# A change to a kernel

A Trainium2 kernel in Tile. Each change is traced through the code before it is run; then its result is given, and at the end why.

## The inputs

From the reference program:

~~~python
D_MODEL = 1024
BATCH = 1
SEQ = 256
DEPTH = 2
F32 = jnp.float32
GRID_W = 64
CTX_LEN = 256
EPS = 1e-6
LRU_WIDTH = D_MODEL // 2
LRU_BLOCKS = 8
LRU_BLOCK = LRU_WIDTH // LRU_BLOCKS
LRU_C = 8.0
CONV_W = 4
CONV_PAD = (2, 1)
GLA_HEADS = 4
GLA_DK = 64
GLA_DV = 128
GLA_KEY = GLA_HEADS * GLA_DK
GLA_VAL = GLA_HEADS * GLA_DV
GLA_RANK = 16
GLA_TAU = 16.0
GLA_CHUNK = 64
MIX_WIDTH = LRU_WIDTH + GLA_VAL
EVEN_SPLITS = (LRU_WIDTH, LRU_WIDTH, GLA_KEY, GLA_KEY, GLA_VAL, GLA_VAL, GLA_RANK, GLA_RANK)
EVEN_IN = sum(EVEN_SPLITS)
ATT_HEADS = 8
KV_HEADS = 2
Q_PER_KV = ATT_HEADS // KV_HEADS
HEAD_DIM = 128
ROPE_THETA = 10000.0
Q_BLOCK = 128
QKV_SPLITS = (ATT_HEADS * HEAD_DIM, KV_HEADS * HEAD_DIM, KV_HEADS * HEAD_DIM)
QKV_WIDTH = sum(QKV_SPLITS)
N_GROUPS = 4
EXPERTS_PER_GROUP = 4
N_EXPERTS = N_GROUPS * EXPERTS_PER_GROUP
EXPERT_HIDDEN = 512
TOP_K = 2
kernel_name = "hybrid_rglru_gla_gqa_hmoe_dit"
~~~

The reference program's inputs, by name, type and shape:

~~~text
x: float32 [1, 256, 1024]
c: float32 [1, 1024]
ctx: float32 [1, 256, 1024]
c_ctx: float32 [1024]
norm1: float32 [2, 1024]
norm2: float32 [2, 1024]
w_ada: float32 [2, 1024, 6144]
b_ada: float32 [2, 6144]
ev_w_in: float32 [1, 1024, 2592]
ev_conv_w: float32 [1, 4, 512]
ev_conv_b: float32 [1, 512]
ev_lru_wa: float32 [1, 2, 8, 64, 64]
ev_lru_ba: float32 [1, 2, 512]
ev_lru_wi: float32 [1, 2, 8, 64, 64]
ev_lru_bi: float32 [1, 2, 512]
ev_lru_lam: float32 [1, 2, 512]
ev_gla_wg: float32 [1, 2, 16, 256]
ev_gla_bg: float32 [1, 2, 256]
ev_gla_norm: float32 [1, 128]
ev_w_out: float32 [1, 1024, 1024]
od_w_qkv: float32 [1, 1024, 1536]
od_q_norm: float32 [1, 128]
od_k_norm: float32 [1, 128]
od_w_o: float32 [1, 1024, 1024]
moe_wg: float32 [2, 1024, 4]
moe_bg: float32 [2, 4]
moe_we: float32 [2, 1024, 16]
moe_be: float32 [2, 16]
moe_w1: float32 [2, 16, 1024, 512]
moe_w3: float32 [2, 16, 1024, 512]
moe_w2: float32 [2, 16, 512, 1024]
~~~

## The kernel

This version passes the check below. Parts that the changes do not touch are left out, as marked.

~~~python
from contextlib import ExitStack
import numpy as np
import concourse.bass as bass
import concourse.tile as tile
from concourse import mybir
from concourse._compat import with_exitstack
from concourse.masks import make_identity
F32 = mybir.dt.float32
F32R = mybir.dt.float32r
BF16 = mybir.dt.bfloat16
I32 = mybir.dt.int32
AF = mybir.ActivationFunctionType
# ... lines 13 to 16 left out
P = 128
# ... lines 18 to 20 left out
EPS = 1e-6
NE = 16
NU = 12
BIG = 8
SEQ = (0, 8, 1, 2, 9, 3, 4, 10, 5, 6, 7, 11)
# ... lines 26 to 92 left out
ZY = 1
# ... lines 94 to 113 left out
        self.tc, self.engine, self.on = tc, engine, False
# ... lines 115 to 123 left out
def backbone(ctx, tc, I, out):
# ... lines 125 to 128 left out
        for e, nm in ((act, "a"), (dve, "d"), (pool, "g"), (pe, "p"), (sp, "s")):
            e.on = nm in names
    const = ctx.enter_context(tc.tile_pool(name="const", bufs=1))
    rt = ctx.enter_context(tc.tile_pool(name="rt", bufs=1))
    raw_p = ctx.enter_context(tc.tile_pool(name="raw", bufs=N_RAW))
    split_p = ctx.enter_context(tc.tile_pool(name="split", bufs=N_SPLIT))
    acc_p = ctx.enter_context(tc.tile_pool(name="acc", bufs=N_ACC, space=PSUM))
    aux_p = ctx.enter_context(tc.tile_pool(name="aux", bufs=3, space=PSUM))
    ada_p = ctx.enter_context(tc.tile_pool(name="ada", bufs=1, space=PSUM))
    dram = ctx.enter_context(tc.tile_pool(name="dram", bufs=1, space=DRAM))
    def acc():
        return acc_p.tile([P, 512], F32, tag="acc", name="acc")
# ... lines 141 to 143 left out
    slots = [(split_p, ("hi", "lo"))] * N_ADA + [(raw_p, "raw")] * N_RAW
# ... lines 145 to 181 left out
                r = Pair(*(pl.tile([P, 1024], F32R, tag=t, name="raw").bitcast(F32) for t in tag))
# ... lines 183 to 190 left out
                r = pl.tile([P, 2048], F32, tag=tag, name="raw")
# ... lines 192 to 277 left out
        where.update((key, n) for n, (key, _) in enumerate(order))
# ... lines 279 to 301 left out
    ident = const.tile([P, P], F32, name="ident")
# ... lines 303 to 313 left out
    act.activation(ce, cv, AF.Exp, scale=-1.0)
# ... lines 315 to 323 left out
    def rsqrt(dst, ssum, n, scale):
        v = const.tile([P, n], F32, tag="rs_v", name="rs_v", bufs=3)
        dve.tensor_scalar(v, ssum, scale, EPS, op0=ALU.mult, op1=ALU.add)
        rsqrt_of(dst, v, n)
    def rsqrt_of(dst, v, n):
        t = const.tile([P, n], F32, tag="rs_t", name="rs_t", bufs=3)
        pool.tensor_tensor(dst, v, half_neg[:, 0:n], op=ALU.pow)
        dve.tensor_tensor(t, dst, dst, op=ALU.mult)
        dve.scalar_tensor_tensor(t, t, -0.5, v, op0=ALU.mult, op1=ALU.mult)
        dve.scalar_tensor_tensor(dst, t, 1.5, dst, op0=ALU.add, op1=ALU.mult)
# ... lines 334 to 336 left out
            ada_ps["ps"] = ada_p.tile([P, 512], F32, tag="ada", name="ada")
        ps, b = ada_ps["ps"], 3 * l + j
# ... lines 339 to 351 left out
        for _ in range(min(n, len(ada_todo))):
# ... lines 353 to 362 left out
            ad0_ps[n] = ada_p.tile([P, 512], F32, tag="ada", name="ad0")
# ... lines 364 to 371 left out
        ps = []
# ... lines 373 to 386 left out
        ps = aux()
# ... lines 388 to 433 left out
    def split(src, on_act=True):
        hi = split_p.tile([P, 1024], F32R, tag="hi", name="whi")
        lo = split_p.tile([P, 1024], F32R, tag="lo", name="wlo")
# ... lines 437 to 454 left out
        pe.matmul(ps, a[0], b[0], start=first, stop=False)
        pe.matmul(ps, a[0], b[1], start=False, stop=False)
        pe.matmul(ps, a[1], b[0], start=False, stop=last)
# ... lines 458 to 466 left out
    def unit_cols(name, b, hT, done, tokens_still, tiles=range(4), halves=(0, 1), after=None, on_act=True,
# ... lines 468 to 470 left out
        if by_tile:
            parts = []
            for h in halves:
                raw = feed((name, b, h))
# ... lines 475 to 486 left out
        for n, h in enumerate(halves):
            raw = feed((name, b, h))
# ... lines 489 to 506 left out
    def norm_T(hp, wide):
        ss = hp.tile([P, 4], F32, name="ss1")
        rs = hp.tile([P, 4], F32, name="rs1")
# ... lines 510 to 516 left out
            jk = split_p.tile([P, D], F32R, tag="hi", name="jk")
# ... lines 518 to 527 left out
        ps, rows = aux(), tmp("rows")
# ... lines 529 to 558 left out
    def first_unit(hT, parts, done):
# ... lines 560 to 566 left out
            x, y = raws[n // 2][:, n % 2 * 1024:(n % 2 + 1) * 1024], split_p.tile([P, 1024], F32R, tag="hi", name="whi")
# ... lines 568 to 570 left out
            y = split_p.tile([P, 1024], F32R, tag="lo", name="wlo")
# ... lines 572 to 590 left out
        x, hi = weights_hi(0)
# ... lines 592 to 594 left out
        for n in range(3):
# ... lines 596 to 600 left out
            x, hi = weights_hi(n + 1)
# ... lines 602 to 670 left out
        for nm, m, c, b in (("A2", n2, 0, 3 * l + 2), ("B2", mod[l], 2, 3 * l + 1)):
# ... lines 672 to 679 left out
        ps = aux()
# ... lines 681 to 684 left out
        ps = aux()
# ... lines 686 to 696 left out
    def route(l, NT, tmp, stream, h2_of, router):
# ... lines 698 to 700 left out
        pl = ada_p.tile([P, 512], F32, tag="ada", name="pl") if l else acc()
# ... lines 702 to 776 left out
        def scale(t):
            rss[t] = rt.tile([P, 1], F32, tag=f"r2{t}", name="r2")
            rsqrt_of(rss[t], ssq[:, t0 + t, 1:2], 1)
        def tile_(t, late=False):
            i = stream(t)
            if l:
                for h in range(2):
                    sl = slice(h * 512, (h + 1) * 512)
                    x = xres[:, t0 + t, sl].rearrange("q (p k) -> q p k", k=4)
                    hi, lo = (v[:, t, sl].rearrange("q (k p) -> q p k", k=4) for v in h2_of(t))
# ... lines 787 to 814 left out
        R.tile, R.logits, R.scale, R.halves_0 = tile_, both, scale, halves_0
        R.finish = lambda early=None: route_end(R, l, NT, early)
        return R
    def route_end(R, l, NT, early=None):
# ... lines 819 to 857 left out
        def units(counts):
            cf, rank, cap = (rt.tile([P, NE], F32, tag=nm, name=nm) for nm in ("cf", "rank", "cap"))
            R.unit, R.half = (rt.tile([P, NE], F32, name=nm) for nm in ("unit", "half"))
            big = square_of(aux()[:, 0:NE * NE])
            dve.tensor_tensor(cf, counts, cfb, op=ALU.add)
            ci, cj = (cf.unsqueeze(d).to_broadcast([P, NE, NE]) for d in (2, 1))
            dve.tensor_tensor(big, cj, ci, op=ALU.is_gt)
            dve.tensor_reduce(rank, big, axis=AX.X, op=ALU.add)
            dve.tensor_scalar(cap, rank, float(BIG), None, op0=ALU.is_ge)
            dve.tensor_scalar(R.half, rank, float(BIG + 4), None, op0=ALU.is_ge)
            dve.tensor_scalar(cap, cap, -float(P // 2), float(P), op0=ALU.mult, op1=ALU.add)
            dve.scalar_tensor_tensor(R.unit, R.half, -4.0, rank, op0=ALU.mult, op1=ALU.add)
            R.rank = rank
            return cap
        def experts():
            big, of = square_of(aux()[:, 0:NE * NE]), rt.tile([P, NE], F32, tag="of", name="of")
# ... lines 874 to 914 left out
            small = split_p.tile([P, 1024], F32R, tag="hi", name="oh").bitcast(BF16)
# ... lines 916 to 962 left out
        def prepare(room=None):
# ... lines 964 to 970 left out
            if l == 0:
                at = R.Mf.rearrange("p t g e -> p t (g e)")
                dve.tensor_tensor(at, pos, cap.unsqueeze(1).to_broadcast([P, NT, NE]), op=ALU.subtract)
            for k in range(2):
# ... lines 975 to 977 left out
                row = rt.tile([P, NT], F32, tag=f"dst{k}", name=f"dst{k}")
                dve.tensor_scalar(row, tid[:, 0:NT], float(k * NTK), None, op0=ALU.add)
                w_ = row, wq[k].rearrange("p t o -> p (t o)"), tid[:, 0:NT]
                for n, x in zip((1, 2, 0), w_):
                    dve.tensor_tensor(v[:, :, n, :], M[k], x.unsqueeze(2).to_broadcast([P, NT, NE]), op=ALU.mult)
                R.vals.append(v)
        def tables(base, nm):
            ps, ne = aux(), R.vals[0].shape[3]
            for n in range(2 * NT):
                t, k = n // 2, n % 2
                oh = rt.tile([P, P], F32, tag="oh", name="oh", bufs=N_OH)
                dve.tensor_scalar(oh, iota, float(base), R.pk[k][:, t, :], op0=ALU.add, op1=ALU.is_equal)
                pe.matmul(ps[:, 0:3 * ne], oh, R.vals[k][:, t].rearrange("p a e -> p (a e)"),
                          start=(n == 0), stop=(n == 2 * NT - 1))
            w = rt.tile([P, ne], F32, tag=nm + "w", name=nm + "w")
            ix = rt.tile([P, 2 * ne], I32, tag=nm + "i", name=nm + "i")
            far = rt.tile([P, 2 * ne], F32, tag=nm + "f", name=nm + "f")
# ... lines 995 to 1002 left out
    def gather(l, dst, idx):
        n = h2d[l].shape[0]
        pool.indirect_dma_start(out=dst, out_offset=None, in_=h2d[l],
# ... lines 1006 to 1011 left out
    def spare(l, wk, d4, e, jx, jw, nb=2, c2=None):
# ... lines 1013 to 1021 left out
        for hf in range(2):
            ps = aux()
            for kk in range(4):
                k = 4 * hf + kk
                pe.transpose(ps[:, kk * P:(kk + 1) * P], xg[:, k * P:(k + 1) * P], ident)
            if c2 is None:
                act.activation(xT[:, hf * 512:(hf + 1) * 512], ps, AF.Copy)
# ... lines 1029 to 1034 left out
        for m in range(4):
            ps = aux()
            for n, w in enumerate((I["w1"], I["w3"])):
# ... lines 1038 to 1049 left out
            sl = wk.tile([P, 512], F32, tag="sl", name="slv", bufs=nb)
            act.activation(sl[:, 0:P], ps[:, 0:P], AF.Silu)
            dve.tensor_tensor(he[:, m, :], sl[:, 0:P], ps[:, P:2 * P], op=ALU.mult)
        ps = aux()
        for k in range(4):
            pe.transpose(ps[:, k * P:(k + 1) * P], he[:, k, :], ident)
        hT = wk.tile([P, 512], F32, tag="sl", name="hTv", bufs=nb)
        act.activation(hT, ps, AF.Copy)
        y = d4("yv")
        for m in range(4):
            wt = d4("wv")
            src = I["w2"][l, bass.ds(e, 1)].rearrange("o (k p) n -> (o p) k n", p=P)
# ... lines 1062 to 1066 left out
            act.activation(y[:, m * 256:(m + 1) * 256], ps[:, 0:256], AF.Copy, scale=cw)
        scatter(l, ci[:, 1:2], y)
    pa = ExitStack()
    hp = pa.enter_context(tc.tile_pool(name="hp", bufs=1))
    tp = pa.enter_context(tc.tile_pool(name="tp", bufs=N_TMP0))
    wp = pa.enter_context(tc.tile_pool(name="wp", bufs=N_WIDE))
    raw2_p = ctx.enter_context(tc.tile_pool(name="raw2", bufs=N_RAW2, side="right", reuse_waits="tile"))
    def tmp(name="t"):
        return tp.tile([P, 512], F32, tag="t", name=name)
    def wide(name="w"):
        if name in IN_B.split():
            return raw2_p.tile([P, 2048], F32, tag="raw", name=name).rearrange("p (m n) -> p m n", m=4)
        return wp.tile([P, 4, 512], F32, tag="w", name=name)
    pcol = hp.tile([P, 4, 12], F32, name="pcol")
    sp.dma_start(pcol, I["pcol"])
    for t in range(4):
        src = I["ctx"] if t < 2 else I["x"]
        sp.dma_start(xres[:, t, :], src[(t % 2) * P:(t % 2 + 1) * P, :])
    hb = hp.tile([P, 4, 4], F32, name="hb")
    dve.tensor_scalar(hb, pcol[:, :, 5:9], 0.5, None, op0=ALU.mult)
# ... lines 1087 to 1089 left out
    act.activation(e_, e_, AF.Exp, scale=-1.0)
# ... lines 1091 to 1104 left out
    slots += [(raw2_p, "raw")] * N_RAW2
# ... lines 1106 to 1108 left out
    def take_xa(m, ps):
        act.activation(xa[:, m, :], ps, AF.Copy)
# ... lines 1111 to 1117 left out
    def lru(d):
        th, a, b, q = (wide(n + str(d)) for n in ("th", "a", "b", "q"))
        for m in range(4):
            blk = slice(m * P, (m + 1) * P)
# ... lines 1122 to 1124 left out
            act.activation(th[:, m, :], pr, AF.Tanh, scale=0.5, bias=hb[:, m, d:d + 1])
            act.activation(b[:, m, :], pi, AF.Tanh, scale=0.5, bias=hb[:, m, 2 + d:3 + d])
            act.activation(a[:, m, :], th[:, m, :], AF.Exp, scale=nsp4[:, m, d:d + 1], bias=nsp4[:, m, d:d + 1])
            act.activation(th[:, m, :], th[:, m, :], AF.Tanh, scale=sp4[:, m, d:d + 1], bias=sp4[:, m, d:d + 1])
# ... lines 1129 to 1131 left out
        act.activation(q, q, AF.Sqrt, scale=0.25)
        for m in range(4):
# ... lines 1134 to 1137 left out
            else:
                for s, init in ((0, 0.0), (256, h[:, 0:1])):
                    sl = slice(s, s + 256)
# ... lines 1141 to 1148 left out
    sp.dma_start(gbc, I["gbc"])
    gnb = hp.tile([P, P], F32, name="gnb")
    sp.dma_start(gnb, I["gnb"])
    msk = hp.tile([P, 2, P], I32, name="msk")
    sp.dma_start(msk, I["gmask"])
    wlr = hp.tile([P, KD, 32], F32, name="wlr")
    sp.dma_start(wlr, I["w_lr"])
    wg4 = tmp("wg4")
    sp.dma_start(wg4, I["wg4"])
    lru(0)
    z_todo = list(range(8))
    def zeros(at):
# ... lines 1161 to 1165 left out
        for _ in range(n):
            i = z_todo.pop(0)
            (act, pool)[Z_Q].dma_start(yd[0][i * P:(i + 1) * P, :].rearrange("p (c n) -> p c n", n=512),
                                       zero.unsqueeze(1).to_broadcast([P, 2, 512]))
    zeros(0)
    qk = wide("qk")
    def take_qk(m, ps):
        with tc.high_priority():
            act.activation(qk[:, m, :], ps, AF.Copy)
    pin("qk")
# ... lines 1176 to 1185 left out
    act.activation(lrp, plr, AF.Copy)
    az, mz = wide("az"), wide("mz")
    for n in range(4):
# ... lines 1189 to 1191 left out
        bias = gbc[:, d, ct:ct + 1]
        act.activation(az[:, n, :], pz, AF.Abs, bias=bias)
        dve.tensor_scalar(mz[:, n, :], pz, bias, 0.0, op0=ALU.add, op1=ALU.min)
    act.activation(az, az, AF.Exp, scale=-1.0)
    act.activation(az, az, AF.Ln, bias=1.0)
# ... lines 1197 to 1201 left out
    for n in range(4):
        r = slice(None) if n < 2 else slice(None, None, -1)
        dve.tensor_tensor(mz[:, n, :], mz[:, n, :], az[:, n, :], op=ALU.subtract)
# ... lines 1205 to 1208 left out
    for d in range(2):
        dd = slice(2 * d, 2 * d + 2)
        g4 = g[:, dd, :].rearrange("p n (c i) -> p (n c) i", i=CH)
        last = g4[:, :, CH - 1:CH] if d == 0 else g4[:, :, 0:1]
        dve.tensor_tensor(kd[:, dd, :].rearrange("p n (c i) -> p (n c) i", i=CH), g4,
                          last.to_broadcast([P, 16, CH]), op=ALU.subtract)
        act.activation(kd[:, dd, :], kd[:, dd, :], AF.Exp, scale=-1.0 / 16)
        act.activation(dec[:, dd, :], last.rearrange("p (n c) o -> p n (c o)", n=2), AF.Exp, scale=1.0 / 16)
        dve.tensor_tensor(kd[:, dd, :], kd[:, dd, :], qk[:, 2:4, :], op=ALU.mult)
        act.activation(kg[:, dd, :], g[:, dd, :], AF.Exp, scale=-1.0 / 16)
        pool.tensor_tensor(kg[:, dd, :], kg[:, dd, :], qk[:, 2:4, :], op=ALU.mult)
        act.activation(qg[:, dd, :], g[:, dd, :], AF.Exp, scale=1.0 / 16)
        dve.scalar_tensor_tensor(qg[:, dd, :], qg[:, dd, :], 0.125, qk[:, 0:2, :], op0=ALU.mult, op1=ALU.mult)
    zeros(1)
    vt = wide("v")
    def take_v(m, ps):
        with tc.high_priority():
            act.activation(vt[:, m, :], ps, AF.Copy)
# ... lines 1227 to 1230 left out
    for n in range(4):
        ps = aux()
        for t in range(4):
            pe.transpose(ps[:, t * P:(t + 1) * P], kd[:, n, t * P:(t + 1) * P], ident)
        act.activation(kdT[:, n, :], ps, AF.Copy)
    S = {}
    for d in range(2):
        seq = list(range(8)) if d == 0 else [3, 2, 1, 0, 7, 6, 5, 4]
        for ct in range(2):
            n4 = 2 * d + ct
            dsb = [aux(), aux()]
            for c in seq[:-1]:
                pr, t = c % 2, c // 2
                row = slice(pr * CH, (pr + 1) * CH)
# ... lines 1245 to 1262 left out
    def take_r(m, ps):
        th = sg[:, m, :]
        act.activation(th, ps, AF.Tanh, scale=0.5)
        dve.scalar_tensor_tensor(th, th, 1.0, ps, op0=ALU.add, op1=ALU.mult)
        th3 = th.rearrange("p (h e) -> p h e", h=4)
        dve.scalar_tensor_tensor(th3, th3, 0.5, gnb.unsqueeze(1).to_broadcast([P, 4, P]),
# ... lines 1269 to 1275 left out
    half = [slice(pr * CH, (pr + 1) * CH) for pr in range(2)]
    for tpr in range(2):
        at = {}
        for d in range(2):
            ps = [aux(), aux()]
            for ti in range(2):
                tok = slice((2 * tpr + ti) * P, (2 * tpr + ti + 1) * P)
# ... lines 1283 to 1293 left out
            for pr in range(2):
# ... lines 1295 to 1297 left out
                if not G_HALF:
                    dve.copy_predicated(av, msk[:, d:d + 1, :].to_broadcast([P, 4, P]), pv)
                else:
                    for cp, hc in enumerate(half):
                        dve.copy_predicated(av[hc, :, hc], msk[hc, d:d + 1, hc].to_broadcast([CH, 4, CH]),
# ... lines 1303 to 1305 left out
        ps = [aux(), aux()]
        for ti in range(2):
            t = 2 * tpr + ti
            for ct in range(2):
                reg = slice((2 * ti + ct) * P, (2 * ti + ct + 1) * P)
# ... lines 1311 to 1323 left out
        for pr in range(2):
            o, jk = ob[:, 2 * tpr + pr, :], tmp("jk")
            act.activation(o, ps[pr], AF.Copy)
            for ti in range(2):
                for ct in range(2):
                    reg = slice((2 * ti + ct) * P, (2 * ti + ct + 1) * P)
                    n = (2 * tpr + ti) * 4 + 2 * ct + pr
                    act.activation(jk[:, 0:P], o[:, reg], AF.Square, accum_out=oss[:, n:n + 1])
    rsqrt(ors, oss, 16, 1.0 / P)
# ... lines 1333 to 1335 left out
    for t in range(4):
        for h in range(4):
            n = 4 * t + h
            ct, pr = h // 2, h % 2
            reg = slice((2 * (t % 2) + ct) * P, (2 * (t % 2) + ct + 1) * P)
            hs_ = slice(h * P, (h + 1) * P)
            dve.scalar_tensor_tensor(yb[:, t, hs_], ob[:, 2 * (t // 2) + pr, reg], ors[:, n:n + 1],
                                     sg[:, t, hs_], op0=ALU.mult, op1=ALU.mult)
# ... lines 1344 to 1347 left out
    def take_ga(m, ps):
        x2, x3 = tmp("ga2"), tmp("ga3")
        act.activation(x2, ps, AF.Square)
        dve.tensor_scalar(x2, x2, 0.044715, 1.0, op0=ALU.mult, op1=ALU.add)
        dve.tensor_tensor(x3, x2, ps, op=ALU.mult)
        act.activation(x3, x3, AF.Tanh, scale=GELU_C)
        dve.scalar_tensor_tensor(x3, x3, 1.0, ps, op0=ALU.add, op1=ALU.mult)
        dve.scalar_tensor_tensor(ya[:, m, :], x3, 0.5, ya[:, m, :], op0=ALU.mult, op1=ALU.mult)
    unit_cols("w_in", 4, hT, take_ga, False, after=ada_in)
    for b in range(4):
        ps = aux()
        for t in range(4):
            pe.transpose(ps[:, t * P:(t + 1) * P], yb[:, t, b * P:(b + 1) * P], ident)
        act.activation(mhi[:, 4 + b, :], ps, AF.Copy)
        dve.tensor_tensor(mlo[:, 4 + b, :], ps, mhi[:, 4 + b, :].bitcast(F32), op=ALU.subtract)
    for m in range(4):
        act.activation(mhi[:, m, :], ya[:, m, :], AF.Copy)
        dve.tensor_tensor(mlo[:, m, :], ya[:, m, :], mhi[:, m, :].bitcast(F32), op=ALU.subtract)
    pin("mix")
    load_router()
    for t in range(4):
        src = I["ctx"] if t < 2 else I["x"]
# ... lines 1370 to 1384 left out
    for n in range(2):
        def add_res(t, ps, n=n):
            y = tmp("y")
            sl = slice(n * 512, (n + 1) * 512)
# ... lines 1389 to 1391 left out
            if n == 1:
                if t == LATE_T:
                    late_h2[0](1)
                R.scale(t)
# ... lines 1396 to 1409 left out
    if N_SP0:
        more_slots(split_p, N_SP0, ("hi", "lo"))
# ... lines 1412 to 1416 left out
    xh_p = ctx.enter_context(tc.tile_pool(name="xh", bufs=2, reuse_waits="tile"))
    parts_p = pm.enter_context(tc.tile_pool(name="parts", bufs=N_PARTS, reuse_waits="tile"))
# ... lines 1419 to 1423 left out
    xg01 = parts_p.tile([P, 2048], F32, tag="raw", name="xg01")
    act.activation(xg01.rearrange("p (n s) -> p n s", s=P), iota.unsqueeze(1).to_broadcast([P, 16, P]), AF.Copy, scale=0.0)
    xs, hs = {}, {}
# ... lines 1427 to 1454 left out
    def prep_x(i):
        xg = xgs.pop(i)
        two = SEQ[i] >= BIG
        xh = xh_p.tile([P, KD, P], F32 if two else F32R, tag="xh", name="xf" if two else "xh")
        xl = None if two else xh_p.tile([P, KD, P], F32R, tag="xl", name="xl")
        for hf in range(2):
            ps = aux()
            for kk in range(4):
                k = 4 * hf + kk
                pe.transpose(ps[:, kk * P:(kk + 1) * P], xg[:, k * P:(k + 1) * P], ident)
            a = xh[:, 4 * hf:4 * hf + 4, :].rearrange("p k n -> p (k n)")
            act.activation(a, ps, AF.Copy)
            if not two:
                b = xl[:, 4 * hf:4 * hf + 4, :].rearrange("p k n -> p (k n)")
                dve.tensor_tensor(b, ps, a.bitcast(F32), op=ALU.subtract)
        xs[i] = xh, xl
    def halves(ps, lhsT, raws, sl, first, last):
        for o in range(2):
            c = slice(o * (P // 2), (o + 1) * (P // 2))
# ... lines 1474 to 1491 left out
    def hidden(i, n, h):
        if h == 0:
            hs[i, n] = acc()
        xh, xl = xs[i]
        if SEQ[i] >= BIG:
            raws = [feed((n, 0, i, o, h)) for o in range(2)]
            for kk in range(4):
                k = 4 * h + kk
                halves(hs[i, n], xh[:, k, :], raws, slice(kk * 512, (kk + 1) * 512), k == 0, k == KD - 1)
            return
        for q, wh, wl in quarters(i, n, h):
            for kk in range(2):
                k = 4 * h + 2 * q + kk
                mm3(hs[i, n], (xh[:, k, :], xl[:, k, :]), [x[:, kk * 512:(kk + 1) * 512] for x in (wh, wl)],
# ... lines 1506 to 1509 left out
    def last_tokens(i):
        u = slice(SEQ[i], SEQ[i] + 1)
# ... lines 1512 to 1520 left out
    def turn_last(i):
        ps = aux()
        for t in range(4):
            pe.transpose(ps[:, t * P:(t + 1) * P], last_ow[:, (i - NU + N_LAST) * 512 + t * P:][:, 0:P], ident)
        act.activation(back[i - NU], ps, AF.Copy)
# ... lines 1526 to 1550 left out
    if CAP:
        state["cap"] = where["w_qkv", 2, 0] + CAP - 1 - KA0
    def get_parts():
        state["cap"] = len(order)
        for t in F_ORDER:
            if t < N_PARTS:
                pt = parts_p.tile([P, 2048], F32, tag="raw", name="pt")
                parts[t] = fetch_moe(0, {"ya": pt[:, 0:D], "yb": pt[:, D:2 * D]}.get, t, 4)
            else:
                parts[t] = fetch_moe(0, d4, t, 4)
    def merge(t):
        ya, yb = parts[t]
        dve.tensor_tensor(ya, ya, yb, op=ALU.add)
        for n in range(2):
            sl = slice(n * 512, (n + 1) * 512)
# ... lines 1566 to 1569 left out
    state["lo"] = dve
    for e in range(NU):
        two = SEQ[e] >= BIG
# ... lines 1573 to 1577 left out
        sl = wk.tile([P, 512], F32, tag="sl", name="sl")
        act.activation(sl, hs[e, 0], AF.Silu)
# ... lines 1580 to 1582 left out
        with high_if(HE):
            dve.tensor_tensor(he.rearrange("q k p -> q p k"), sl.rearrange("q (p k) -> q p k", k=4),
                              hs[e, 1].rearrange("q (p k) -> q p k", k=4), op=ALU.mult)
        if e + 1 < NU:
            hidden(e + 1, 0, 0)
        ps = aux()
        for k in range(4):
            pe.transpose(ps[:, k * P:(k + 1) * P], he[:, k, :], ident)
        hh = wk.tile([P, 512], F32 if two else F32R, tag="hh", name="hf" if two else "hh")
        if not two:
            hl = wk.tile([P, 512], F32R, tag="hl", name="hl")
        with high_if(HE):
            act.activation(hh, ps, AF.Copy)
            if not two:
                dve.tensor_tensor(hl, ps, hh.bitcast(F32), op=ALU.subtract)
# ... lines 1598 to 1602 left out
        py = [acc(), acc()]
        for h in range(2):
            if two:
                raws = [feed((2, 0, e, o, h)) for o in range(2)]
                for n in range(2):
                    for kk in range(2):
                        k = 2 * h + kk
                        halves(py[n], hh[:, k * P:(k + 1) * P], raws,
                               slice(kk * D + n * 512, kk * D + (n + 1) * 512), k == 0, k == 3)
            else:
                for q, wh, wl in quarters(e, 2, h):
                    k = 2 * h + q
                    ks = slice(k * P, (k + 1) * P)
                    for n in range(2):
                        ws = slice(n * 512, (n + 1) * 512)
# ... lines 1618 to 1632 left out
        if e >= NU - N_LAST:
            yh, yl = last_y[e] = [wk.tile([P, D], F32R, tag="d4", name="yl", bufs=N_D4) for _ in range(2)]
            for n in range(2):
                sl = slice(n * 512, (n + 1) * 512)
                act.activation(yh[:, sl], py[n], AF.Copy, scale=wgt[:, SEQ[e]:SEQ[e] + 1])
                dve.scalar_tensor_tensor(yl[:, sl], py[n], wgt[:, SEQ[e]:SEQ[e] + 1], yh[:, sl].bitcast(F32),
                                         op0=ALU.mult, op1=ALU.subtract)
        else:
            y = d4("y")
            for n in range(2):
                act.activation(y[:, n * 512:(n + 1) * 512], py[n], AF.Copy, scale=wgt[:, SEQ[e]:SEQ[e] + 1])
            scatter(0, ix[:, NU + SEQ[e]:NU + SEQ[e] + 1], y)
    def finish_moe(t):
        for n in range(2):
            sl = slice(n * 512, (n + 1) * 512)
# ... lines 1648 to 1655 left out
            square(t, n, wk.tile([P, 512], F32, tag=("sl", "he")[n], name="jk"))
    A1, B1 = A1B1
    hs1 = [{}, {}]
    def norm1(s, tiles, xn_of, v_of):
        xn = {}
        for t in tiles:
            rs = rt.tile([P, 1], F32, tag=f"r1{t}", name="r1")
            rsqrt_of(rs, ssq[:, t, 1:2], 1)
            xn[t] = xn_of(t)
            if s in XN_ACT:
                act.activation(xn[t], xres[:, t, :], AF.Copy, scale=rs)
            elif s in XN_POOL:
                pool.tensor_scalar(xn[t], xres[:, t, :], rs, None, op0=ALU.mult)
            else:
                dve.tensor_scalar(xn[t], xres[:, t, :], rs, None, op0=ALU.mult)
        for k2 in range(0, KD, 2):
            ps = aux()
            for k in (k2, k2 + 1):
                for n, t in enumerate(tiles):
                    c = 256 * (k - k2) + n * P
                    pe.transpose(ps[:, c:c + P], xn[t][:, k * P:(k + 1) * P], ident)
            for k in (k2, k2 + 1):
                v = v_of()
                if s in N1_ACT:
                    act.activation(v, ps[:, 256 * (k - k2):256 * (k - k2) + 256], AF.Identity,
                                   scale=A1[:, k, s:s + 1], bias=B1[:, k, s:s + 1])
# ... lines 1682 to 1684 left out
                for n, t in enumerate(tiles):
                    hi, lo = (x[t][:, k, :] for x in hs1)
                    act.activation(hi, v[:, n * P:(n + 1) * P], AF.Copy)
                    (pool if (s, k % 2) in LO_POOL else dve).tensor_tensor(
                        lo, v[:, n * P:(n + 1) * P], hi.bitcast(F32), op=ALU.subtract)
    hi_ = ExitStack()
    if FIN_HIGH:
        hi_.enter_context(tc.high_priority())
    pin("fin")
    finish_moe(0)
    finish_moe(1)
    ada_go(KA0)
    if GATE:
        state["one"] = wk.tile([P, 512], F32, tag=("sl", "he")[GATE - 1], name="one")[:, 0:1]
        act.activation(state["one"], ones, AF.Copy)
    for t in range(2):
        for n in range(2):
            hs1[n][t] = xh_p.tile([P, KD, P], F32R, tag=("xh", "xl")[n], name="h1")
    norm1(1, (0, 1), lambda t: parts[t][0], lambda: wk.tile([P, 256], F32, tag="v", name="v", bufs=N_V))
    if FIN_HIGH == 1:
        hi_.close()
    finish_moe(2)
    finish_moe(3)
    hi_.close()
    ada_go(KA)
    pm.close()
    pb = ExitStack()
# ... lines 1712 to 1721 stand in the diff
        for t in (2, 3):
            hs1[n][t] = h[:, :, (t - 2) * P:(t - 1) * P]
    raw4_p = ctx.enter_context(tc.tile_pool(name="raw4", bufs=N_RAW4, side="right", reuse_waits="tile"))
    pin("n10")
    norm1(0, (2, 3), lambda t: xp.tile([P, D], F32, tag="xn", name="xn"),
          lambda: xp.tile([P, 256], F32, tag="v", name="v"))
    class Tokens:
        def __init__(self, tiles):
            self.tiles = tiles
# ... lines 1731 to 1736 stand in the diff
    p2 = ExitStack()
# ... lines 1738 to 1769 stand in the diff
        return [pl.tile(shape, F32R, name=name + x) for x in "hl"]
    def put(dst, src, at=lambda x: x):
        hi = at(dst[0])
        act.activation(hi, src, AF.Copy)
        if len(dst) == 2:
            dve.tensor_tensor(at(dst[1]), src, hi.bitcast(F32), op=ALU.subtract)
    def mm(ps, a, b, first=True, last=True):
        if len(a) == 2:
            mm3(ps, a, b, first, last)
        else:
            pe.matmul(ps, a[0], b[0], start=first, stop=last)
    kT = parts_of(hp2, [P, 2, 512], "kT", S3)
# ... lines 1782 to 1793 stand in the diff
            more_slots(xh_p, 2, ("xh", "xl"))
        if R4_AT == n:
            more_slots(raw4_p, N_RAW4)
    slots_at(0)
    state["high"] = HIGH_KV
    state["lo"] = (dve, pool)[KV_POOL]
    pin("kv")
    los[:] = LO_KV
    unit_cols("w_qkv", 2, hT, take_kv, True, by_tile=True)
    state["high"] = True
    state["lo"] = dve
# ... lines 1805 to 1813 stand in the diff
                    pe.transpose(pt[:, h * P:(h + 1) * P], z[:, h * P:(h + 1) * P], ident)
                qT[b, t] = parts_of(hp2, [P, 512], f"qT{b}{t}", S3)
                put(qT[b, t], pt)
            pending.append(turn)
        return f
    pin("q")
# ... lines 1820 to 1825 stand in the diff
    ada_go(Q1)
    flush()
    los[:] = LO_W
    pin("att")
# ... lines 1830 to 1846 stand in the diff
        g, p = h // 4, prob.pop((h, t))
        pt = aux()
        for k in range(4):
            pe.transpose(pt[:, k * P:(k + 1) * P], p[:, k * P:(k + 1) * P], ident)
        if t == 2:
            pT[h] = [[tp1.tile([P, 512], F32R, tag="t", name="pT") if V3 else tmp1("pT") for _ in range(1 + V3)]
                     for _ in range(2)]
        for k in range(2):
            put(pT[h][k], pt[:, k * 256:(k + 1) * 256].rearrange("p (k n) -> p k n", k=2),
                lambda x: x.rearrange("p (k n) -> p k n", k=2)[:, :, (t - 2) * P:(t - 1) * P])
        if t == 3:
            def out_():
                po = acc()
                q = pT.pop(h)
                for k in range(4):
                    mm(po[:, 0:256], [x[:, k, g * P:(g + 1) * P] for x in vv],
                       [x[:, (k % 2) * 256:(k % 2 + 1) * 256] for x in q[k // 2]], k == 0, k == 3)
                act.activation(ohi[:, h, :], po[:, 0:256], AF.Copy)
                dve.tensor_tensor(olo[:, h, :], po[:, 0:256], ohi[:, h, :].bitcast(F32), op=ALU.subtract)
            pending.append(out_)
    items = [(h, t) for h in range(8) for t in (2, 3)]
    for n in range(ATT_LAG):
        scores(*items[n])
    for n, it in enumerate(items):
        if n + ATT_LAG < len(items):
            scores(*items[n + ATT_LAG])
        flush()
# ... lines 1874 to 1876 left out
        if left > 8 >= len(ada_todo) or n == 0 and left <= 8:
            g1 = rows(tmp1, 0, 4, mod[1], 0)
        if left and not ada_todo:
            n2 = scale2(tmp1, 1)
# ... lines 1881 to 1886 left out
    h2s = [h2_p.tile([P, 2, D], F32R, name="h2" + n) for n in ("hi", "lo")]
# ... lines 1888 to 1892 left out
    tmp3 = tmp1
    pin("wo")
    for n in range(2):
        if n == 0:
            R = route(1, 2, tmp3, lambda t: 0, lambda t: h2s, router)
        def add_res1(t, ps, n=n):
# ... lines 1899 to 1903 left out
            if n == 1:
                R.scale(t)
# ... lines 1906 to 1917 left out
    def one_hots(q):
        oh, es = h2_p.tile([P, 2, 4, HC], F32R, tag="oh", name="oh", bufs=1), slice(4 * q, 4 * q + 4)
        for t in range(2):
            dve.scalar_tensor_tensor(oh[:, t], iota[:, 0:HC].unsqueeze(1).to_broadcast([P, 4, HC]), 1.0,
                                     pm_[:, t, es].unsqueeze(2).to_broadcast([P, 4, HC]), op0=ALU.add, op1=ALU.is_equal)
# ... lines 1923 to 1930 left out
    more_slots(split_p, N_SPLIT, ("hi", "lo"))
# ... lines 1932 to 1937 left out
    for k in range(2):
        dst = wt if k == 0 else tw
        dve.tensor_tensor(dst, R.M[k], R.wq[k].to_broadcast([P, 2, NE]), op=ALU.mult)
# ... lines 1941 to 1946 left out
    def gather_quad(q, k2, bank):
# ... lines 1948 to 1952 left out
        oh, ps = OH[q], bank()
# ... lines 1954 to 1958 left out
        for n, k in enumerate((k2, k2 + 1)):
            v, (A2, B2) = ps[:, n * 256:(n + 1) * 256], (c2[m][:, k, :] for m in ("A2", "B2"))
            act.activation(x[k // 4][:, k % 4, :], v, AF.Identity, scale=A2, bias=B2)
        for o in range(2):
            xT[2 * q + o] = [x[k // 4][:, k % 4, o * P:(o + 1) * P] for k in range(KD)]
    def back_pair(p):
        ps, es = ada_p.tile([P, 512], F32, tag="ada", name="cT"), slice(2 * p, 2 * p + 2)
        ohs = [OH[p // 2][:, t, 2 * (p % 2):2 * (p % 2) + 2, :].bitcast(F32).rearrange("p e s -> p (e s)")
               for t in range(2)]
        for t in range(2):
            pe.transpose(ps[:, t * P:(t + 1) * P], ohs[t], ident)
# ... lines 1970 to 1972 left out
        act.activation(ct_, ps[:, 0:256], AF.Copy)
# ... lines 1974 to 1978 left out
        return ada_p.tile([P, 512], F32, tag="ada", name="gat")
# ... lines 1980 to 2017 left out
    def half_of(p, n, h, between=None):
# ... lines 2019 to 2021 left out
        for kk in range(4):
            k = 4 * h + kk
            both(hs2[p, n], p, xT[p][k], raws, slice(kk * 512, (kk + 1) * 512), k == 0, k == KD - 1)
# ... lines 2025 to 2030 left out
    for p in range(NE // 2):
# ... lines 2032 to 2039 left out
        sl, he = (wk.tile([P, 512], F32, tag="y", name=nm, bufs=4) for nm in ("sl", "he"))
# ... lines 2041 to 2048 left out
        def turn_he():
            ps = ada_p.tile([P, 512], F32, tag="ada", name="heT")
            for k in range(4):
                pe.transpose(ps[:, k * P:(k + 1) * P], he[:, k, :], ident)
            act.activation(sl, ps, AF.Copy)
# ... lines 2054 to 2059 left out
        py = [aux(), aux()]
        for h in range(2):
            raws = [feed((2, 1, 2 * p + o, h)) for o in range(2)]
            for i in range(4):
                n, kk = (i % 2, i // 2) if p >= NE // 2 - KKM else (i // 2, i % 2)
                k = 2 * h + kk
                both(py[n], p, sl[:, k * P:(k + 1) * P], raws,
                     slice(kk * D + n * 512, kk * D + (n + 1) * 512), k == 0, k == 3)
            more(4 + 2 * h)
        ys = []
        for n in range(2):
            yh, yl = (wk.tile([P, 512], F32R, tag="y", name=nm, bufs=4) for nm in ("yh", "yl"))
            dve.scalar_tensor_tensor(py[n], py[n], ws, g2[n], op0=ALU.mult, op1=ALU.mult)
            act.activation(yh, py[n], AF.Copy)
            dve.tensor_tensor(yl, py[n], yh.bitcast(F32), op=ALU.subtract)
# ... lines 2075 to 2084 left out
    for n in range(2):
        for t in range(2):
            sl = slice(n * 512, (n + 1) * 512)
            x = xres[:, 2 + t, sl]
            dve.tensor_tensor(x, x, total[t][n], op=ALU.add)
            (sp, act)[t].dma_start(out[0, t * P:(t + 1) * P, sl], x)
    pm.close()
_OUT_SHAPE = (1, 256, 1024)
def _layout(i):
    f = {}
    f["x"] = i["x"].reshape(256, D)
    f["ctx"] = i["ctx"].reshape(256, D)
    f["cvec"] = np.stack([i["c"].reshape(P, KD), i["c_ctx"].reshape(P, KD)], axis=-1)
    f["w_ada"] = i["w_ada"]
    f["b1c"] = i["b_ada"][0, 0:2 * D].reshape(2, KD, P).transpose(2, 0, 1)
    f["n1c"] = i["norm1"].reshape(2, KD, P).transpose(2, 0, 1)
    n2 = np.zeros((2, P, 512), np.float32)
    ba = np.zeros((2, P, 512), np.float32)
    for c in range(4):
        for s in range(2):
            for l in range(2):
                if c < 2:
                    n2[l, 32 * c + 2 * (3 * l + 2) + s] = i["norm2"][l, c * 512:(c + 1) * 512]
                for j in range(3):
                    ba[l, 32 * c + 2 * (3 * l + j) + s] = i["b_ada"].reshape(2, 3, 4, 512)[l, j, c]
    f["n2rows"] = n2
    f["bada"] = ba
    def units(w, cols):
        w = w.reshape(KD, P, -1).transpose(1, 0, 2)
        return np.stack([w[:, :, c:c + 512].reshape(P, KD * 512) for c in cols])
    w = i["ev_w_in"][0]
# ... lines 2116 to 2129 stand in the diff
        pc[:, :, n] = r.reshape(4, P).T
    f["pcol"] = pc
    f["gbc"] = i["ev_gla_bg"][0].reshape(2, 2, P).transpose(2, 0, 1)
    wg = np.zeros((P, 2, 256), np.float32)
    for c in range(4):
        for d in range(2):
            wg[32 * c + 16 * d:32 * c + 16 * d + 16, d] = i["ev_gla_wg"][0, d]
    f["wg4"] = wg.reshape(P, 512)
    f["gnb"] = np.broadcast_to(i["ev_gla_norm"][0], (P, P))
    bd = np.zeros((2, 2, P, 4, P), np.float32)
    for g, nm in enumerate(("ev_lru_wa", "ev_lru_wi")):
        for n in range(8):
            r = 64 * (n % 2)
            bd[g, :, r:r + 64, n // 2, r:r + 64] = i[nm][0, :, n]
    f["bd"] = bd.reshape(2, 2, P, 512).transpose(2, 1, 0, 3).reshape(P, 4, 512)
    j, q = np.arange(P)[:, None], np.arange(P)[None, :]
    same = j // CH == q // CH
    f["gmask"] = np.stack([same & (j <= q), same & (j >= q)], axis=1).astype(np.int32)
    rw = np.zeros((2, P, KD, 20), np.float32)
    for nm, cs in (("moe_wg", slice(0, 4)), ("moe_we", slice(4, 20))):
        rw[0, :, :, cs] = i[nm][0].reshape(KD, P, -1).transpose(1, 0, 2)
        rw[1, :, :, cs] = i[nm][1].reshape(2, P, 4, -1).transpose(1, 0, 2, 3).reshape(P, KD, -1)
    f["rw"] = rw.transpose(1, 0, 2, 3)
    rb = np.concatenate([i["moe_bg"], i["moe_be"]], axis=1)
    f["rb"] = np.broadcast_to(rb[None], (P, 2, 20))
    q = np.arange(4)
    f["upm"] = np.broadcast_to((q[None, :] >= q[:, None]).astype(np.int32), (P, 4, 4))
    f["iota"] = np.broadcast_to(np.arange(P).astype(np.float32), (P, P))
    f["tid"] = (np.arange(P)[:, None] + P * np.arange(4)[None] + 1).astype(np.float32)
    rows = np.stack([np.concatenate([f["tid"], f["tid"]], 1), np.concatenate([f["tid"], f["tid"] + NTOK], 1)], -1)
    f["rows4"] = np.concatenate([rows // 32 * 32, rows % 32], -1).astype(np.float32)
    for n in ("w1", "w3", "w2"):
        f[n] = i["moe_" + n]
    return {k: np.ascontiguousarray(v) for k, v in f.items()}
def kernel(**inputs):
    import concourse.bacc as bacc
    from concourse.bass_utils import run_bass_kernel_spmd
    feeds = _layout({k: np.asarray(v) for k, v in inputs.items()})
# ... lines 2168 to 2175 left out
~~~

## The check

Each version is built for the chip and then run in the instruction-level simulator with its race detector on. The run must end, and the outputs must be finite and agree with the reference within bounds. A version can fail by a data race, a semaphore race, a deadlock, NaN or inf, wrong values, a read of memory that it has not written, or a refusal by the build. The simulator fills memory that was never written with NaN and refuses most reads of bytes that still belong to an earlier tile. Tile gives a tile its slot at its first write; tiles of one tag take their slots in the order in which the code first writes them, while other ready work may be reordered; a deadlock over slots is found when the kernel is built.

## Change 1, to the kernel above

~~~diff
--- before.py
+++ after.py
@@ -1712,10 +1712,12 @@
     hp1 = pb.enter_context(tc.tile_pool(name="hp1", bufs=1, reuse_waits="tile"))
     px = ExitStack()
     xp = px.enter_context(tc.tile_pool(name="xn", bufs=4, reuse_waits="tile"))
-    rope = hp1.tile([P, 2, 2, 64], F32, name="rope")
+    qkc = hp1.tile([P, 2], F32, name="qkc")
+    act.dma_start(qkc, I["qkc"])
+    rope, qkn = (xp.tile([P, 2, 2, P], F32, name=n, bufs=1) for n in ("rope", "qkn"))
     act.dma_start(rope, I["rope"])
-    qkn = hp1.tile([P, 2, P], F32, name="qkn")
     act.dma_start(qkn, I["qkn"])
+    turns = [hp1.tile([P, 2, 2, P], F32, name=f"turns{w}") for w in range(2)]
     raw3_p = ctx.enter_context(tc.tile_pool(name="raw3", bufs=2, side="right", reuse_waits="tile"))
     for n in range(2):
         h = raw3_p.tile([P, KD, 256], F32R, tag="raw", name="h1")
@@ -1731,6 +1733,9 @@
         def __getitem__(self, key):
             _, k, t = key
             return self.tiles[t.start // P][:, k, :]
+    for w in range(2):
+        dve.tensor_tensor(turns[w], rope, qkn[:, w].unsqueeze(2).to_broadcast([P, 2, 2, P]), op=ALU.mult)
+    del rope, qkn
     hT = [Tokens(x) for x in hs1]
     px.close()
     tp1 = pb.enter_context(tc.tile_pool(name="tp1", bufs=N_TMP1, reuse_waits="tile"))
@@ -1738,32 +1743,20 @@
     hp2 = p2.enter_context(tc.tile_pool(name="hp2", bufs=1, reuse_waits="tile"))
     def tmp1(name="t"):
         return tp1.tile([P, 512], F32, tag="t", name=name)
-    def heads(raw, w, n, t):
-        hs_ = hp1.tile([P, n], F32, tag="hs", name="hs", bufs=4)
-        rs = hp1.tile([P, n], F32, tag="hr", name="hr", bufs=4)
+    def squares(raw, n, ss):
         y = tmp1("hy")
         for h in range(n):
-            act.activation(y[:, h * P:(h + 1) * P], raw[:, h * P:(h + 1) * P], AF.Square, accum_out=hs_[:, h:h + 1])
-        rsqrt(rs, hs_, n, 1.0 / P)
-        for h in range(n):
-            sl = slice(h * P, (h + 1) * P)
-            dve.scalar_tensor_tensor(y[:, sl].rearrange("p (two j) -> p j two", two=2),
-                                     raw[:, sl].rearrange("p (j two) -> p j two", two=2), rs[:, h:h + 1],
-                                     qkn[:, w, :].rearrange("p (j two) -> p j two", two=2),
-                                     op0=ALU.mult, op1=ALU.mult)
-        if t < 2:
-            return y
-        z, a, b = (y, tmp1("ha"), tmp1("hb")) if ZY else (tmp1("hz"), tmp1("ha"), tmp1("hb"))
-        y4, z4, a4, b4 = (x[:, 0:n * P].rearrange("p (h two j) -> p h two j", h=n, two=2) for x in (y, z, a, b))
-        co, si = (rope[:, t - 2, k:k + 1, :].to_broadcast([P, n, 64]) for k in range(2))
-        x1, x2 = y4[:, :, 0, :], y4[:, :, 1, :]
-        dve.tensor_tensor(a4[:, :, 0, :], x1, co, op=ALU.mult)
-        dve.tensor_tensor(a4[:, :, 1, :], x1, si, op=ALU.mult)
-        pool.tensor_tensor(b4[:, :, 0, :], x2, si, op=ALU.mult)
-        pool.tensor_tensor(b4[:, :, 1, :], x2, co, op=ALU.mult)
-        dve.tensor_tensor(z4[:, :, 0, :], a4[:, :, 0, :], b4[:, :, 0, :], op=ALU.subtract)
-        dve.tensor_tensor(z4[:, :, 1, :], a4[:, :, 1, :], b4[:, :, 1, :], op=ALU.add)
-        return z
+            act.activation(y[:, h * P:(h + 1) * P], raw[:, h * P:(h + 1) * P], AF.Square, accum_out=ss[:, h:h + 1])
+        return y
+    def turned_by(raw, w, n, t, a):
+        b = tmp1("hb")
+        x, a4, b4 = (v[:, 0:n * P].rearrange("p (h two j) -> p h two j", h=n, two=2) for v in (raw, a, b))
+        co, si = (turns[w][:, k, t - 2].rearrange("p (two j) -> p two j", two=2).unsqueeze(1)
+                  .to_broadcast([P, n, 2, 64]) for k in range(2))
+        dve.tensor_tensor(a4, x, co, op=ALU.mult)
+        dve.tensor_tensor(b4, x[:, :, ::-1, :], si, op=ALU.mult)
+        dve.tensor_tensor(a[:, 0:n * P], a[:, 0:n * P], b[:, 0:n * P], op=ALU.add)
+        return a
     def parts_of(pl, shape, name, three):
         if not three:
             return [pl.tile(shape, F32, name=name)]
@@ -1782,12 +1775,24 @@
     vv = parts_of(hp2, [P, 4, 256], "vv", V3)
     def take_kv(t, ps):
         put(vv, ps[:, 256:512], lambda x: x[:, t, :])
-        z = heads(ps[:, 0:256], 1, 2, t)
+        hs_, rs = (hp1.tile([P, 2], F32, tag=nm, name=nm, bufs=2) for nm in ("hs", "hr"))
+        y = squares(ps, 2, hs_)
+        rsqrt(rs, hs_, 2, 1.0 / P)
+        z = turned_by(ps, 1, 2, t, tmp1("ha")) if t >= 2 else ps
+        for g in range(2):
+            sl = slice(g * P, (g + 1) * P)
+            act.activation(y[:, sl], z[:, sl], AF.Copy, scale=rs[:, g:g + 1])
         def turn():
             pt = aux()
             for g in range(2):
-                pe.transpose(pt[:, g * P:(g + 1) * P], z[:, g * P:(g + 1) * P], ident)
-            put(kT, pt[:, 0:256].rearrange("p (g n) -> p g n", g=2), lambda x: x[:, :, t * P:(t + 1) * P])
+                pe.transpose(pt[:, g * P:(g + 1) * P], y[:, g * P:(g + 1) * P], ident)
+            hi, lo = (x[:, :, t * P:(t + 1) * P] for x in kT)
+            pt = pt[:, 0:256].rearrange("p (g n) -> p g n", g=2)
+            if t >= 2:
+                put(kT, pt, lambda x: x[:, :, t * P:(t + 1) * P])
+            else:
+                act.activation(hi, pt, AF.Copy, scale=qkc[:, 1:2])
+                dve.scalar_tensor_tensor(lo, pt, qkc[:, 1:2], hi.bitcast(F32), op0=ALU.mult, op1=ALU.subtract)
         pending.append(turn)
     def slots_at(n):
         if XH_AT == n:
@@ -1805,9 +1810,15 @@
     state["one"] = None
     slots_at(1)
     qT = {}
+    qs, qr = (hp1.tile([P, 2, 2, 4], F32, name=nm) for nm in ("qs", "qr"))
+    def norms_q(b):
+        ss, dst = (x[:, b].rearrange("p t h -> p (t h)") for x in (qs, qr))
+        v = const.tile([P, 8], F32, tag="rs_v", name="rs_v", bufs=3)
+        dve.tensor_scalar(v, ss, P * EPS, None, op0=ALU.add)
+        rsqrt_of(dst, v, 8)
     def take_q(b):
         def f(t, ps):
-            z = heads(ps, 0, 4, t)
+            z = turned_by(ps, 0, 4, t, squares(ps, 4, qs[:, b, t - 2]))
             def turn():
                 pt = aux()
                 for h in range(4):
@@ -1820,6 +1831,7 @@
     los[:] = LO_Q
     for b in range(2):
         unit_cols("w_qkv", b, hT, take_q(b), True, (2, 3), by_tile=True)
+        norms_q(b)
         ada_go(KQ)
         if b == 0:
             slots_at(2)
@@ -1830,17 +1842,17 @@
     slots_at(3)
     ohi = raw3_p.tile([P, KD, 256], F32R, tag="raw", name="ohi")
     olo = raw3_p.tile([P, KD, 256], F32R, tag="raw", name="olo")
-    SC = float(P) ** -0.5
     prob, pT = {}, {}
     def scores(h, t):
         ps = acc()
         mm(ps, [x[:, (h % 4) * P:(h % 4 + 1) * P] for x in qT[h // 4, t]], [x[:, h // 4, :] for x in kT])
-        mx = hp1.tile([P, 1], F32, tag="mx", name="mx", bufs=4)
-        sm = hp1.tile([P, 1], F32, tag="sm", name="sm", bufs=4)
+        mx = hp1.tile([P, 1], F32, tag="mx", name="mx", bufs=3)
+        sm = hp1.tile([P, 1], F32, tag="sm", name="sm", bufs=3)
         dve.tensor_reduce(mx, ps, axis=AX.X, op=ALU.max)
-        dve.tensor_scalar(mx, mx, -SC, None, op0=ALU.mult)
+        sc = qr[:, h // 4, t - 2, h % 4:h % 4 + 1]
+        dve.scalar_tensor_tensor(mx, mx, -1.0, sc, op0=ALU.mult, op1=ALU.mult)
         p = prob[h, t] = tmp1("p")
-        act.activation(p, ps, AF.Exp, scale=SC, bias=mx, accum_out=sm)
+        act.activation(p, ps, AF.Exp, scale=sc, bias=mx, accum_out=sm)
         dve.reciprocal(sm, sm)
         dve.tensor_scalar(p, p, sm, None, op0=ALU.mult)
     def values(h, t):
@@ -2116,14 +2128,19 @@
     f["w_in"] = units(w, (0, 1024, 1536, 2048, 512))
     f["w_lr"] = w.reshape(KD, P, -1).transpose(1, 0, 2)[:, :, 2560:2592]
     f["w_out"] = units(i["ev_w_out"][0], (0, 512))
-    f["w_qkv"] = units(i["od_w_qkv"][0], (0, 512, 1024))
+    apart = np.concatenate([np.arange(0, P, 2), np.arange(1, P, 2)])
+    cols = np.arange(1536)
+    cols[:1280] = (np.arange(0, 1280, P)[:, None] + apart[None]).reshape(-1)
+    f["w_qkv"] = units(i["od_w_qkv"][0][:, cols], (0, 512, 1024))
     f["w_o"] = units(i["od_w_o"][0], (0, 512))
     fr = np.float32(10000.0) ** (-np.arange(32, dtype=np.float32) / np.float32(32))
     tt = np.arange(256)
     ang = np.concatenate([(tt // 64).astype(np.float32)[:, None] * fr, (tt % 64).astype(np.float32)[:, None] * fr], 1)
-    f["rope"] = np.stack([np.cos(ang), np.sin(ang)], 1).astype(np.float32).reshape(2, P, 2, 64).transpose(1, 0, 2, 3)
-    qk = np.concatenate([i["od_q_norm"], i["od_k_norm"]])
-    f["qkn"] = np.broadcast_to(qk[None], (P, 2, P))
+    co, si = (g(ang).astype(np.float32).reshape(2, P, 64) for g in (np.cos, np.sin))
+    f["rope"] = np.stack([np.concatenate([co, co], 2), np.concatenate([-si, si], 2)]).transpose(2, 0, 1, 3)
+    qk = np.concatenate([i["od_q_norm"], i["od_k_norm"]])[:, apart]
+    f["qkn"] = np.broadcast_to(np.stack([qk, np.roll(qk, 64, 1)], 1)[None], (P, 2, 2, P))
+    f["qkc"] = qk.T
     pc = np.zeros((P, 4, 12), np.float32)
     rows = [*i["ev_conv_w"][0], i["ev_conv_b"][0], *i["ev_lru_ba"][0], *i["ev_lru_bi"][0], *i["ev_lru_lam"][0]]
     for n, r in enumerate(rows):
~~~

### Trace

1. Hunks in order.
 - Setup: `qkc` [P,2] added in `hp1`. `rope` and `qkn`, now [P,2,2,128] (2048 bytes per partition each), move to `xp` with bufs=1. `turns[0..1]`, 2048 bytes each, are added in `hp1`.
 - After `Tokens`: two products fill `turns`, then `del rope, qkn`.
 - `heads` is replaced by `squares` and `turned_by` (tags "t").
 - `take_kv`: tags hs and hr have bufs=2, the scale is applied on ScalarE, and `kT` is split by hand for t<2.
 - `qs`, `qr`, `norms_q` are new; `take_q` no longer normalises.
 - `scores`: `SC` becomes a column of `qr`; mx and sm drop from 4 to 3 bufs.
 - `_layout`: permuted `w_qkv` columns, new `rope`, `qkn`, `qkc`.

2. Do the host shapes match the tiles? `co` and `si` are (2,128,64). Concatenation on axis 2 gives (2,128,128), stacking gives (k,t,128,128), and `transpose(2, 0, 1, 3)` gives (P,k,t,128), which matches `rope`. `np.stack([qk, np.roll(qk, 64, 1)], 1)` is (w,k,128), broadcast to (P,2,2,128). `qk.T` is (128,2), made contiguous by the return line. The shapes agree. The lines that declare `I` from the feeds (2168 on) are left out.

3. Is the permutation the old rotation? Old code wrote y with "(two j)" from raw with "(j two)", so even columns came first. `apart` is 0,2,..,126,1,3,..,127. `cols[:1280]` covers ten heads of 128: eight q heads and two k heads. Columns 1280 to 1535, the values, are unchanged, and `take_kv` still takes them from `ps[:, 256:512]` of unit 2 (columns 1024 to 1535). Keys are `ps[:, 0:256]`.
 Queries and keys carry the same order, so their dot product is unchanged.

4. Is the rotation right by sign and weight? First half: a = x1·q1·cos, and b takes `x[:, :, ::-1, :]`, so x2, times −sin and rolled weight q2. The sum is x1q1cos − x2q2sin, as before. Second half: x2q2cos + x1·(+sin)·q1, as before. `turns[w][:, k, t - 2]` picks tile 0 for t=2 and tile 1 for t=3; the old index was `rope[:, t - 2, k]`. Correct for both.

5. Who writes `turns`, and when? `rope` and `qkn` are written by DMA. The loop `dve.tensor_tensor(turns[w], rope, qkn[:, w].unsqueeze(2)...)` comes before `px.close()` and before any `turned_by`. qkn[:, w] is [P,2,128], then [P,2,1,128], broadcast over t. Later `tp1` tiles may land on the bytes of `rope`, but Tile tracks that release through those readers. `del` removes only Python names; the sole printed closure that read them, `heads`, is gone.

6. Are the new operands legal? That is three free dimensions, the size of the three 3-D patterns the Trainium skill gives for the tensor-tensor layout under DVE scalar operands. Only one tensor input is from PSUM, within the PSUM rule of the Trainium skill. The reversed view starts at column 64 of head 0 and goes back to 0, so it stays in bounds. The final add has two SBUF inputs, both from partition 0, so the quadrant hazard does not arise. A [P,1] fp32 activation scale has a precedent in `wgt[...]`.

7. Trips of `take_kv`. t=0: `squares` writes y[:,0:256] and hs_ columns 0 and 1; `rsqrt` gives rs; z=ps; both halves of y are overwritten by ps·rs, after the square junk (WAW, tracked). The transpose puts head dimension on partitions, so `qkc[:, 1:2]` is the permuted key weight per partition. `hi` gets scaled pt and `lo` gets pt·weight − hi: a correct split. PSUM enters the DVE op once.
 t=2: z=`ha` already carries the weight through turns[1], and y = z·rs is put without a scale. RMS is invariant under the reordering. t=3 is the same.
 Does `hi, lo = (... for x in kT)` always get two? It needs `S3` true. `S3` is set in left-out lines, so this stays unconfirmed; a false `S3` would stop the build.

8. Slot trouble in tag "t"? t=2 first writes hy, then ha, then hb; ha and hb end before the turn runs and only y is held. The old code also used hy, ha and hb with y held. In `take_q` only hy and hb are used, with hy serving as `a`. Demand does not rise. hs and hr with two slots: t=2 reuses t=0's slot after its `rsqrt` and copies, none of which depend on t=2. mx and sm with three slots: each is consumed within its `scores` call. No cycle appears.

9. Is `qs` complete when `norms_q(b)` reads it? `squares(ps, 4, qs[:, b, t - 2])` fills four columns at t=2 and four at t=3 by `accum_out`, covering all eight. `f` must run inside `unit_cols`. Its body is partly left out, though `done` is an argument there and only turns are appended to `pending`. `qr[:, b]` is written whole by pool pow before the refinement reads it. rs_v and rs_t at width 8 fit under the existing width-16 users, and `half_neg` already serves n=16.

10. Is the softmax scale right? v = ss + 128·EPS, so dst = (128(mean+EPS))^−½ = rs·128^−½, the old `SC` times the row norm. In `scores`, sc = qr[:, h//4, t−2, h%4]; for h=5, t=3 that is qr[:,1,1,1], written by `norms_q(1)`. sc is positive, so mx = −max·sc bounds the exponent at 0. Items run (0,2) to (7,3), all after both `norms_q` calls, so no unwritten bytes are reached.

11. Space. `hp1` gains 4096 − 2048 for turns over the old tables, 64+64 bytes of content for qs and qr, and a small qkc, less the dropped buffers: about 2 KiB. `xp` gains 4 KiB while open. The total cannot be formed because the pool counts are left out. The trimmed bufs hint at little room.

12. Forecast. No certain fault was found. The riskiest new access is the read of `qs` in `norms_q`, closed in print by `accum_out=ss[:, h:h + 1]` for both tiles within `unit_cols(...)` ahead of `norms_q(b)`. Remaining doubt lies in SBUF room and `S3`, both at build time. The version is expected to pass.

Verdict before the run: it passes the check (chance of passing: 80 in 100).

### Result

The version passed the check. It also gave the right result on a Trainium2 chip.

## Why change 1 passed

A near version deadlocked:

~~~text
DeadlockException: Deadlock detected!
Tile turns_5709 (needed by I-5814, InstTensorTensor from kernel.py::118) is waiting for a slot of tag 'turns' (without tag= or offset=, a tile's tag is its name) of pool 'hp1' (bufs=1); all of that tag's slots are held by turns_5708.
Tile acc_6136 (needed by I-6158, InstMatmult from kernel.py::118) is waiting for a slot of tag 'acc' (without tag= or offset=, a tile's tag is its name) of pool 'acc' (bufs=4); all of that tag's slots are held by acc_5820, acc_5821, acc_6021, acc_6022.
Tile pl_6786 (needed by I-6871, InstMemset from kernel.py::118) is waiting for a slot of tag 'ada' of pool 'ada' (bufs=1); all of that tag's slots are held by ada_6418.
[cut]
~~~

From that version to this one:

~~~diff
--- before.py
+++ after.py
@@ -1715,5 +1715,8 @@
     qkc = hp1.tile([P, 2], F32, name="qkc")
     act.dma_start(qkc, I["qkc"])
-    turns = [hp1.tile([P, 2, 2, P], F32, name="turns") for _ in range(2)]
+    rope, qkn = (xp.tile([P, 2, 2, P], F32, name=n, bufs=1) for n in ("rope", "qkn"))
+    act.dma_start(rope, I["rope"])
+    act.dma_start(qkn, I["qkn"])
+    turns = [hp1.tile([P, 2, 2, P], F32, name=f"turns{w}") for w in range(2)]
     raw3_p = ctx.enter_context(tc.tile_pool(name="raw3", bufs=2, side="right", reuse_waits="tile"))
     for n in range(2):
@@ -1731,4 +1734,7 @@
             _, k, t = key
             return self.tiles[t.start // P][:, k, :]
+    for w in range(2):
+        dve.tensor_tensor(turns[w], rope, qkn[:, w].unsqueeze(2).to_broadcast([P, 2, 2, P]), op=ALU.mult)
+    del rope, qkn
     hT = [Tokens(x) for x in hs1]
     px.close()
@@ -1738,9 +1744,4 @@
     def tmp1(name="t"):
         return tp1.tile([P, 512], F32, tag="t", name=name)
-    rope, qkn = (tmp1(n).rearrange("p (c t j) -> p c t j", c=2, t=2) for n in ("rope", "qkn"))
-    act.dma_start(rope, I["rope"])
-    act.dma_start(qkn, I["qkn"])
-    for w in range(2):
-        dve.tensor_tensor(turns[w], rope, qkn[:, w].unsqueeze(2).to_broadcast([P, 2, 2, P]), op=ALU.mult)
     def squares(raw, n, ss):
         y = tmp1("hy")
@@ -1775,5 +1776,5 @@
     def take_kv(t, ps):
         put(vv, ps[:, 256:512], lambda x: x[:, t, :])
-        hs_, rs = (hp1.tile([P, 2], F32, tag=nm, name=nm, bufs=4) for nm in ("hs", "hr"))
+        hs_, rs = (hp1.tile([P, 2], F32, tag=nm, name=nm, bufs=2) for nm in ("hs", "hr"))
         y = squares(ps, 2, hs_)
         rsqrt(rs, hs_, 2, 1.0 / P)
@@ -1846,6 +1847,6 @@
         ps = acc()
         mm(ps, [x[:, (h % 4) * P:(h % 4 + 1) * P] for x in qT[h // 4, t]], [x[:, h // 4, :] for x in kT])
-        mx = hp1.tile([P, 1], F32, tag="mx", name="mx", bufs=4)
-        sm = hp1.tile([P, 1], F32, tag="sm", name="sm", bufs=4)
+        mx = hp1.tile([P, 1], F32, tag="mx", name="mx", bufs=3)
+        sm = hp1.tile([P, 1], F32, tag="sm", name="sm", bufs=3)
         dve.tensor_reduce(mx, ps, axis=AX.X, op=ALU.max)
         sc = qr[:, h // 4, t - 2, h % 4:h % 4 + 1]
~~~

The easiest place to break is the pair of `turns` tiles, since both stay live together. `turns[1]` is read in `take_kv` at t=2 and 3, and `turns[0]` only later, in `take_q`. `hp1` is a pool of `bufs=1`, and a tile without `tag=` or `offset=` takes its name as tag, as the message itself states.

The near version made both under `name="turns"`, so they shared one slot. Its message says `turns_5709`, needed by I-5814, an InstTensorTensor, waits while `turns_5708` holds all slots of tag 'turns'. I-5814 is likely the multiply that fills `turns[1]`. `turns_5708` cannot be given up before its readers in `take_q`, and the key work that comes earlier in the code needs `turns[1]`. The waits on `acc` and `ada` are likely consequences.

This version writes `name=f"turns{w}"`: two tags, one slot each, so neither write waits for the other. The `rope` and `qkn` tables are likewise named apart in `xp` and are last read by the multiplies placed before `px.close()`. The near version put those tables in tag "t" of `tp1`; the part of the message printed above, which is cut, names no tile of that tag, and the wait on 'turns' that it shows does not need that difference. That the name change alone would pass is not run.

The trace in hindsight. The forecast was right, but the trace did not close the decisive risk: step 1 lists `turns[0..1]` and step 5 asks who writes them, yet no step checks their tags against `bufs=1`. Step 8 ends "No cycle appears" having examined only "t", hs, hr, mx and sm. 

Recounted: old tables 1024+1024 bytes, `turns` 4096, `qs` and `qr` 64 each, as step 11 has it. Step 7 left `S3` open, and steps 2 and 9 rested in part on left-out lines; the pass settles that `kT` has two parts, that the feeds fit and that `qs` is filled in time. It also settles step 11's space. The right result on the chip was run separately from the simulator.

To carry over. When a change makes several tiles in a loop or comprehension in a `bufs=1` SBUF or PSUM pool, with no `bufs=` of their own, and keeps them all live, check that each has its own tag (without `tag=` or `offset=`, its name); otherwise the second first write waits on a slot whose readers come later.
